# A change to a kernel

A Trainium2 kernel in Tile. Each change is traced through the code before it is run; then its result is given, and at the end why.

## The inputs

From the reference program:

~~~python
D_MODEL = 1024
BATCH = 1
SEQ = 512
DEPTH = 2
HEAD_DIM = 64
A_Q_HEADS = 8
A_KV_HEADS = 2
A_BLOCK = 128
WINDOW = 128
ROPE_THETA = 10000.0
B_HEADS = 8
GRID_W = 64
NA_MAX_KH = 8
NA_KW = 16
NA_QBLOCK_W = 16
NA_SPAN_W = 2 * NA_KW
A_Q_DIM = A_Q_HEADS * HEAD_DIM
A_KV_DIM = A_KV_HEADS * HEAD_DIM
B_DIM = B_HEADS * HEAD_DIM
ATTN_IN = A_Q_DIM + 2 * A_KV_DIM + 3 * B_DIM
ATTN_OUT = A_Q_DIM + B_DIM
SSM_D_INNER = 2 * D_MODEL
SSM_HEAD_DIM = 64
SSM_HEADS = SSM_D_INNER // SSM_HEAD_DIM
SSM_GROUPS = 8
SSM_STATE = 128
SSM_CONV = 5
SSM_CHUNK = 128
SSM_CONV_DIM = SSM_D_INNER + 2 * SSM_GROUPS * SSM_STATE
SSM_IN = SSM_D_INNER + SSM_CONV_DIM + 2 * SSM_HEADS
D_FF = 4 * D_MODEL
DN_ALPHA = (2 * DEPTH) ** 0.25
DN_BETA = (8 * DEPTH) ** -0.25
LN_EPS = 1e-5
RMS_EPS = 1e-5
NEG_INF = -1e30
N_ATTN_LAYERS = (DEPTH + 1) // 2
N_SSM_LAYERS = DEPTH // 2
kernel_name = "hybrid_window_natten_ssd_encoder"
_drawn_inputs = setup_inputs
def setup_inputs(seed: int = 0) -> dict:
    key = jax.random.key(seed)
    ks = jax.random.split(key, 20)
    f32 = jnp.float32
    nrm = lambda k, shp, sc: jax.random.normal(k, shp, f32) * sc
    dt0 = jnp.exp(jax.random.uniform(ks[9], (N_SSM_LAYERS, 2 * SSM_HEADS), f32,
                                     jnp.log(1e-3), jnp.log(1e-1)))
    return {
        "x": nrm(ks[0], (BATCH, SEQ, D_MODEL), 1.0),
        "attn_w_in": nrm(ks[1], (N_ATTN_LAYERS, D_MODEL, ATTN_IN), D_MODEL ** -0.5),
        "attn_sink": nrm(ks[2], (N_ATTN_LAYERS, A_Q_HEADS), 1.0),
        "attn_rpb": nrm(ks[3], (N_ATTN_LAYERS, B_HEADS, 2 * NA_MAX_KH - 1, 2 * NA_KW - 1), 0.1),
        "attn_w_out": nrm(ks[4], (N_ATTN_LAYERS, ATTN_OUT, D_MODEL), ATTN_OUT ** -0.5 * DN_BETA),
        "ssm_w_in": nrm(ks[5], (N_SSM_LAYERS, D_MODEL, SSM_IN), D_MODEL ** -0.5),
        "ssm_conv_w": nrm(ks[6], (N_SSM_LAYERS, SSM_CONV, SSM_CONV_DIM), SSM_CONV ** -0.5),
        "ssm_conv_b": nrm(ks[7], (N_SSM_LAYERS, SSM_CONV_DIM), 0.02),
        "ssm_dt_bias": dt0 + jnp.log(-jnp.expm1(-dt0)),
        "ssm_A_log": jnp.log(jax.random.uniform(ks[10], (N_SSM_LAYERS, 2, SSM_HEADS), f32, 1.0, 16.0)),
        "ssm_D": 1.0 + nrm(ks[11], (N_SSM_LAYERS, SSM_HEADS), 0.05),
        "ssm_norm_w": 1.0 + nrm(ks[12], (N_SSM_LAYERS, SSM_D_INNER), 0.05),
        "ssm_w_out": nrm(ks[13], (N_SSM_LAYERS, SSM_D_INNER, D_MODEL), SSM_D_INNER ** -0.5 * DN_BETA),
        "mlp_w1": nrm(ks[14], (DEPTH, D_MODEL, D_FF), D_MODEL ** -0.5),
        "mlp_w2": nrm(ks[15], (DEPTH, D_FF, D_MODEL), D_FF ** -0.5 * DN_BETA),
        "ln1_g": 1.0 + nrm(ks[16], (DEPTH, D_MODEL), 0.05),
        "ln1_b": nrm(ks[17], (DEPTH, D_MODEL), 0.02),
        "ln2_g": 1.0 + nrm(ks[18], (DEPTH, D_MODEL), 0.05),
        "ln2_b": nrm(ks[19], (DEPTH, D_MODEL), 0.02),
    }
def setup_inputs(seed=0):
    import zlib
    import numpy as np
    out = dict(_drawn_inputs(seed))
    spreads = {}
    factors = {'attn_sink': 8.0,
     'attn_rpb': 8.0,
     'ssm_conv_b': 5.224,
     'ssm_D': 6.158,
     'ssm_norm_w': 3.328}
    for name, (base, spread) in spreads.items():
        noise = np.random.default_rng([zlib.crc32(name.encode()), seed]).standard_normal(out[name].shape)
        drawn = base * np.exp(spread * noise) if base else spread * noise
        out[name] = __import__('jax').numpy.asarray(drawn.astype(out[name].dtype))
    for name, factor in factors.items():
        out[name] = (out[name] * factor).astype(out[name].dtype)
    return out
~~~

## The kernel

This version passes the check below. Parts that the changes do not touch are left out, as marked.

~~~python
from contextlib import ExitStack
import numpy as np
import concourse.bass as bass
import concourse.tile as tile
from concourse import mybir
from concourse._compat import with_exitstack
F32 = mybir.dt.float32
F32R = mybir.dt.float32r
AF = mybir.ActivationFunctionType
ALU = mybir.AluOpType
PSUM = bass.MemoryType.PSUM
DRAM = bass.MemoryType.DRAM
P = 128
T = 512
D = 1024
NT = T // P
KD = D // P
NEG = -1.0e30
ALPHA = 4.0 ** 0.25
LN_EPS = 1e-5
RMS_EPS = 1e-5
QSCALE = 0.125
G = 8
NA_START = (0, 8, 24, 32)
NA_TYPE = (0, 1, 1, 2)
NA_OFF = (16, 8, 0)
LN_EXP_SET = "natural_log_exp_and_others"
_INS = [
# ... lines 29 to 32 left out
class Weights:
    def __init__(self, nc, pool, sources, ahead):
        self.nc = nc
        self.pools = [pool]
        self.ahead = ahead
        self.sources = sources
        self.ready = []
        self.turn = 0
        self.at = 0
    def prepare(self):
# ... lines 43 to 50 left out
        raw = pool.tile([P, 1024], F32, name="w_raw")
        hi = pool.tile([P, 1024], F32R, name="w_hi")
        lo = pool.tile([P, 1024], F32R, name="w_lo")
# ... lines 54 to 57 left out
    def next(self):
        while len(self.ready) < self.ahead + 1 and self.at < len(self.sources):
            self.prepare()
        return self.ready.pop(0)
class Slots:
    def __init__(self, pool):
        self.pool = pool
    def hi(self, dtype=F32R):
        return self.pool.tile([P, T], dtype, name="hi")
    def lo(self, dtype=F32R):
        return self.pool.tile([P, T], dtype, name="lo")
@with_exitstack
def tile_encoder_trunk(ctx: ExitStack, tc: tile.TileContext, a: dict, out: bass.AP, stop=None):
    nc = tc.nc
    PE, ACT, DVE, POOL = nc.tensor, nc.scalar, nc.vector, nc.gpsimd
    const = ctx.enter_context(tc.tile_pool(name="const", bufs=1))
    slots_a = Slots(ctx.enter_context(tc.tile_pool(name="slots_a", bufs=8)))
    slots_b = Slots(ctx.enter_context(tc.tile_pool(name="slots_b", bufs=8)))
    w_pool = ctx.enter_context(tc.tile_pool(name="w", bufs=4))
    dram = ctx.enter_context(tc.tile_pool(name="scratch", bufs=1, space=DRAM))
    mmps = ctx.enter_context(tc.tile_pool(name="mmps", bufs=4, space=PSUM))
    def mm_bank():
        t = mmps.tile([P, 512], F32, name="mm")
        return t
    def banks_of(stack, counts):
        pools = {n: stack.enter_context(tc.tile_pool(name=f"ps_{n}", bufs=c, space=PSUM))
                 for n, c in counts.items()}
        def bank(name):
            return pools[name].tile([P, 512], F32, name=name)
        return bank
    def bc(ap, shape):
        return ap.broadcast_to(shape)
    sources = []
# ... lines 91 to 103 left out
    ident = const.tile([P, P], F32)
    trif = const.tile([P, P], F32)
    trib = const.tile([P, P], F32)
    half = const.tile([P, 1], F32)
    xh = [slots_a.hi() for _ in range(KD)]
    xl = [slots_a.lo() for _ in range(KD)]
    xT_view = a["xT"].rearrange("(k p) t -> k p t", p=P)
    weights.prepare()
    with tc.tile_pool(name="xload", bufs=KD) as xload:
        for k in range(KD):
            raw = xload.tile([P, T], F32, name="xraw")
# ... lines 115 to 121 left out
    ones = const.tile([P, P], F32)
    DVE.memset(ones, 1.0)
    def split3(ps, lhs_h, lhs_l, rhs_h, rhs_l, first, last):
        PE.matmul(ps, lhs_h, rhs_h, start=first, stop=False)
        PE.matmul(ps, lhs_h, rhs_l, start=False, stop=False)
        PE.matmul(ps, lhs_l, rhs_h, start=False, stop=last)
    def project(ps, chunk, xh, xl, cols=slice(0, T), m=P):
        wh = chunk[0][:, :KD * m].rearrange("p (k m) -> p k m", k=KD)
        wl = chunk[1][:, :KD * m].rearrange("p (k m) -> p k m", k=KD)
        for k in range(KD):
            split3(ps[:m, cols], wh[:, k, :], wl[:, k, :], xh[k][:, cols], xl[k][:, cols],
                   k == 0, k == KD - 1)
    def project_halves(n, xh, xl, m=P):
        chunks = [weights.next() for _ in range(n)]
        banks = [mm_bank() for _ in range(n)]
        for hf in range(2):
            for ck, ps in zip(chunks, banks):
                project(ps, ck, xh, xl, slice(hf * 256, hf * 256 + 256), m)
        return banks
    def split_out(src, hi, lo):
        ACT.activation(hi, src, AF.Copy)
        DVE.tensor_tensor(lo, src, hi.bitcast(F32), op=ALU.subtract)
    class Main:
        def __init__(self, stack, li, load_from, x_slots, h_slots):
            self.x_slots, self.h_slots = x_slots, h_slots
            self.res_pool = stack.enter_context(tc.tile_pool(name=f"res{li}", bufs=1))
            self.w2 = None
            self.tmp = stack.enter_context(tc.tile_pool(name=f"lntmp{li}", bufs=2))
            self.lnp = stack.enter_context(tc.tile_pool(name=f"lnp{li}", bufs=1))
            self.bank = banks_of(stack, {"b": 2, "t": 2})
            self.res = [self.res_pool.tile([P, D], F32, name=f"res{t}") for t in range(NT)]
            for t in range(NT):
                nc.sync.dma_start(out=self.res[t], in_=load_from[t * P:(t + 1) * P, :])
        def more_weights(self, bufs):
            self.w2_ctx = tc.tile_pool(name="w2", bufs=bufs)
            weights.pools = [w_pool, self.w2_ctx.__enter__()]
            weights.turn = 0
        def fewer_weights(self):
            weights.pools = [w_pool]
            self.w2_ctx.__exit__(None, None, None)
        def load_ln(self, row):
            self.g = self.lnp.tile([P, D], F32, name="ln_g")
            self.b = self.lnp.tile([P, D], F32, name="ln_b")
            nc.sync.dma_start(out=self.g, in_=a["ln"][2 * row:2 * row + 1, :].partition_broadcast(P))
            nc.sync.dma_start(out=self.b, in_=a["ln"][2 * row + 1:2 * row + 2, :].partition_broadcast(P))
        def sweep(self, yh, yl, scale_res, finish):
            n = len(yh)
            for hf in range(2):
# ... lines 170 to 182 left out
                for t in range(NT):
# ... lines 184 to 195 left out
                    if finish is not None:
                        if hf == 0:
                            if t == 0:
                                self.stats = [self.tmp.tile([P, 2, 6], F32, name=f"stats{i}")
# ... lines 200 to 204 left out
        def norm(self, t):
            mv = self.tmp.tile([P, 2], F32, name="mv")
            DVE.bn_aggr(mv, self.stats[t])
            ve = self.tmp.tile([P, 1], F32, name="ve")
            DVE.tensor_scalar(ve, mv[:, 1:2], LN_EPS, None, op0=ALU.add)
            rstd = self.tmp.tile([P, 1], F32, name="rstd")
            POOL.tensor_tensor(rstd, ve, half, op=ALU.pow)
            shift = self.tmp.tile([P, 1], F32, name="shift")
            DVE.scalar_tensor_tensor(shift, mv[:, 0:1], -1.0, rstd, op0=ALU.mult, op1=ALU.mult)
            for hf in range(2):
                cols = slice(hf * 512, hf * 512 + 512)
                r = self.res[t][:, cols]
                u = self.tmp.tile([P, 512], F32, name="ln_u")
# ... lines 218 to 223 left out
        def new_xT(self):
            self.xh = [self.x_slots.hi() for _ in range(KD)]
            self.xl = [self.x_slots.lo() for _ in range(KD)]
        def transpose(self, t):
            ts = slice(t * P, t * P + P)
            for kk in range(KD // 4):
                ps = self.bank("t")
                for j in range(4):
                    k = kk * 4 + j
                    PE.transpose(ps[:, j * P:j * P + P], self.res[t][:, k * P:k * P + P], ident)
                for j in range(4):
                    k = kk * 4 + j
                    ACT.activation(self.xh[k][:, ts], ps[:, j * P:j * P + P], AF.Copy)
                    DVE.tensor_tensor(self.xl[k][:, ts], ps[:, j * P:j * P + P],
                                      self.xh[k][:, ts].bitcast(F32), op=ALU.subtract)
        def mlp(self, layer, finish):
            xh, xl = self.xh, self.xl
            for q in range(4):
                hh, hl = [], []
                def act(ps):
                    r = self.tmp.tile([P, T], F32, name="relu")
                    s = self.tmp.tile([P, T], F32, name="sq")
                    h1, h2 = self.h_slots.hi(), self.h_slots.lo()
                    ACT.activation(r, ps, AF.Relu)
                    ACT.activation(h1, r, AF.Square)
                    DVE.tensor_tensor(s, r, r, op=ALU.mult)
                    DVE.tensor_tensor(h2, s, h1.bitcast(F32), op=ALU.subtract)
                    hh.append(h1)
                    hl.append(h2)
# ... lines 253 to 264 left out
    def attention(stack):
        ap = stack.enter_context(tc.tile_pool(name="att", bufs=1))
        wk = stack.enter_context(tc.tile_pool(name="attw", bufs=2))
        bank = banks_of(stack, {"o": 1, "s": 2, "t": 1})
        cos = ap.tile([P, T], F32)
        sin = ap.tile([P, T], F32)
        amask = ap.tile([P, 384], F32)
        nmask = ap.tile([P, 3, 32], F32)
        sink = ap.tile([P, 8], F32)
        nsink = ap.tile([P, 8], F32)
# ... lines 275 to 280 left out
        def rope(ps):
            sw = wk.tile([P, T], F32, name="sw", bufs=1)
            for q, s in enumerate((1, 0, 3, 2)):
                ACT.activation(sw[32 * q:32 * q + 32, :], ps[32 * s:32 * s + 32, :], AF.Copy)
            r = wk.tile([P, T], F32, name="rot", bufs=1)
            DVE.tensor_tensor(r, ps, cos, op=ALU.mult)
            POOL.tensor_tensor(sw, sw, sin, op=ALU.mult)
            DVE.tensor_tensor(r, r, sw, op=ALU.add)
            return r
        def stack_q(src):
            res = []
            for e in range(2):
                s = slice(64 * e, 64 * e + 64)
                o = slice(64 - 64 * e, 128 - 64 * e)
                st = wk.tile([P, T], F32R, name="qst", bufs=4)
                ACT.activation(st[s, :], src[s, :], AF.Copy, scale=QSCALE)
                DVE.scalar_tensor_tensor(st[o, :], src[s, :], QSCALE, st[s, :].bitcast(F32),
                                         op0=ALU.mult, op1=ALU.subtract)
                res.append(st)
            return res
        def stack_k(src, e):
            s = slice(64 * e, 64 * e + 64)
            o = slice(64 - 64 * e, 128 - 64 * e)
            kh = wk.tile([P, T], F32R, name="kh", bufs=4)
            kl = wk.tile([P, T], F32R, name="kl", bufs=4)
            ACT.activation(kh[s, :], src[s, :], AF.Copy)
            ACT.activation(kh[o, :], src[s, :], AF.Copy)
            DVE.tensor_tensor(kl[s, :], src[s, :], kh[s, :].bitcast(F32), op=ALU.subtract)
            DVE.tensor_tensor(kl[o, :], src[s, :], kh[s, :].bitcast(F32), op=ALU.subtract)
            return kh, kl
        def proj():
            ps = mm_bank()
            project(ps, weights.next(), xh, xl)
            return ps
        ops = []
        def finish_pair(o_ps):
            h1, h2 = slots_b.hi(), slots_b.lo()
            split_out(o_ps, h1, h2)
            ops.append((h1, h2))
        vb_d = dram.tile([T, 512], F32, name="vb_d")
        banks = [mm_bank() for _ in range(NT)]
# ... lines 322 to 334 left out
        vj = [ap.tile([P, 2, 512], F32, name=f"vj{j}") for j in range(4)]
# ... lines 336 to 345 left out
        vaT = wk.tile([P, T], F32, name="vaT", bufs=1)
# ... lines 347 to 350 left out
        va = ap.tile([P, NT, P], F32)
        ACT.activation(va.rearrange("p c d -> p (c d)"), v_ps, AF.Copy)
        def attend_a(pair):
# ... lines 354 to 357 left out
            for n in range(NT):
# ... lines 359 to 362 left out
                rm = wk.tile([P, 2], F32, name="rm", bufs=4)
                sm = []
                for e in range(2):
# ... lines 366 to 368 left out
                    s = wk.tile([P, 384], F32, name="s", bufs=4)
# ... lines 370 to 373 left out
                nm = wk.tile([P, 2], F32, name="nm", bufs=4)
                DVE.scalar_tensor_tensor(nm, rm, -1.0, nsink[:, hs], op0=ALU.mult, op1=ALU.min)
                es = wk.tile([P, 2], F32, name="es", bufs=4)
                DVE.tensor_tensor(es, sink[:, hs], nm, op=ALU.add)
                ACT.activation(es, es, AF.Exp)
                den = wk.tile([P, 2], F32, name="den", bufs=4)
# ... lines 380 to 382 left out
                rc = wk.tile([P, 2], F32, name="rc", bufs=4)
# ... lines 384 to 386 left out
                for e in range(2):
                    POOL.tensor_tensor(sm[e][:, :w], sm[e][:, :w], bc(rc[:, e:e + 1], [P, w]), op=ALU.mult)
                    t_ps = bank("t")
                    for i in range(len(blocks)):
                        PE.transpose(t_ps[:, i * P:i * P + P], sm[e][:, i * P:i * P + P], ident)
                    pt = wk.tile([P, 512], F32, name="pt", bufs=4)
                    ACT.activation(pt[:, :w], t_ps[:, :w], AF.Copy)
                    pts.append(pt)
                for i, b in enumerate(blocks):
                    for e in range(2):
                        PE.matmul(o_ps[64 * e:64 * e + 64, n * P:n * P + P], va[:, b, kv:kv + 64],
                                  pts[e][:, i * P:i * P + P], start=(i == 0), stop=(i == len(blocks) - 1))
            finish_pair(o_ps)
        for pair in range(4):
            attend_a(pair)
        def attend_b(pair):
# ... lines 403 to 405 left out
            qb = wk.tile([P, T], F32, name="rot", bufs=1)
# ... lines 407 to 410 left out
            for e in range(2):
                raw = wk.tile([P, 8, 48], F32, name="rpb", bufs=2)
                nc.sync.dma_start(out=raw.rearrange("p r w -> p (r w)"), in_=a["rpb"][2 * pair + e])
                row = []
                for ty in range(3):
                    bt = wk.tile([P, 8, 32], F32, name=f"bias{ty}", bufs=2)
                    POOL.tensor_tensor(bt, raw[:, :, NA_OFF[ty]:NA_OFF[ty] + 32],
                                       bc(nmask[:, ty:ty + 1, :], [P, 8, 32]), op=ALU.add)
                    row.append(bt)
                bias.append(row)
            o_ps = bank("o")
            o_v = o_ps.rearrange("p (r c) -> p r c", c=64)
            for j in range(4):
                s_ps = bank("s")
                rm = wk.tile([P, 2], F32, name="rm", bufs=4)
                nm = wk.tile([P, 2], F32, name="nm", bufs=4)
                den = wk.tile([P, 2], F32, name="den", bufs=4)
                rc = wk.tile([P, 2], F32, name="rc", bufs=4)
                s = wk.tile([P, 512], F32, name="sb", bufs=3)
                for e in range(2):
                    kh, kl = ks[e]
                    q_ap = qs[e][:, j * P:j * P + P]
                    es = slice(256 * e, 256 * e + 256)
                    for i, kk in enumerate((kh, kl)):
                        PE.matmul(s_ps[:, es], q_ap,
                                  kk.rearrange("p (r c) -> p r c", c=64)[:, :, NA_START[j]:NA_START[j] + 32],
                                  start=(i == 0), stop=(i == 1))
                    DVE.tensor_tensor_reduce(
                        s[:, es], s_ps[:, es], bias[e][NA_TYPE[j]].rearrange("p r c -> p (r c)"),
                        1.0, NEG, ALU.add, ALU.max, rm[:, e:e + 1])
                DVE.tensor_scalar(nm, rm, -1.0, None, op0=ALU.mult)
                for e in range(2):
                    es = slice(256 * e, 256 * e + 256)
                    ACT.activation(s[:, es], s[:, es], AF.Exp, bias=nm[:, e:e + 1], accum_out=den[:, e:e + 1])
                DVE.reciprocal(rc, den)
                POOL.tensor_tensor(s.rearrange("p (e k) -> p e k", e=2), s.rearrange("p (e k) -> p e k", e=2),
                                   bc(rc.unsqueeze(2), [P, 2, 256]), op=ALU.mult)
                t_ps = bank("t")
                for i in range(4):
                    PE.transpose(t_ps[:, i * P:i * P + P], s[:, i * P:i * P + P], ident)
                pt = wk.tile([P, 512], F32, name="pt", bufs=4)
                ACT.activation(pt, t_ps, AF.Copy)
                for kt in range(2):
                    for e in range(2):
                        h = 2 * pair + e
                        PE.matmul(o_v[64 * e:64 * e + 64, :, 16 * j:16 * j + 16],
                                  vj[j][:, kt, 64 * h:64 * h + 64],
                                  pt[:, 256 * e + kt * P:256 * e + kt * P + P],
                                  start=(kt == 0), stop=(kt == 1))
            finish_pair(o_ps)
        for pair in range(4):
            attend_b(pair)
        return [o[0] for o in ops], [o[1] for o in ops]
    def ssd(stack, xh, xl):
        sp = stack.enter_context(tc.tile_pool(name="ssd", bufs=1))
        wk = stack.enter_context(tc.tile_pool(name="ssdw", bufs=2))
        bank = banks_of(stack, {"y": 2, "aux": 2})
        cw = sp.tile([P, 32, 5], F32)
        cb_ = sp.tile([P, 32], F32)
        dsk = sp.tile([P, 16], F32)
        nw = sp.tile([P, 16], F32)
        dtb = sp.tile([64, 1], F32)
        alog = sp.tile([64, 1], F32)
        nc.sync.dma_start(out=cw, in_=a["conv_w"].rearrange("p (i k) -> p i k", k=5))
        nc.sync.dma_start(out=cb_, in_=a["conv_b"])
        nc.sync.dma_start(out=dsk, in_=a["d_skip"])
        nc.sync.dma_start(out=nw, in_=a["norm_w"])
        nc.sync.dma_start(out=dtb, in_=a["dt_bias"])
        nc.sync.dma_start(out=alog, in_=a["a_log"])
        reps = sp.tile([P, 1], F32)
        DVE.memset(reps, RMS_EPS)
        dt_tok = sp.tile([P, NT, 64], F32)
        ac_tok = sp.tile([P, NT, 64], F32)
        wdec = sp.tile([P, NT, 64], F32)
        cdec = sp.tile([P, 2, 2, 32], F32)
        ac_d = dram.tile([64, T], F32, name="ac_d")
        def dt_part(ps):
            def tmp(shape=(64, T)):
                t = wk.tile([P, T], F32, name="cv", bufs=10)
                return t[:shape[0], :shape[1]]
            u = tmp()
            ACT.activation(u, ps[:64, :], AF.Identity, bias=dtb)
            e = tmp()
            DVE.scalar_tensor_tensor(e, u, -1.0, u, op0=ALU.mult, op1=ALU.max)
            ACT.activation(e, e, AF.Exp, scale=-1.0)
            w = tmp()
            DVE.tensor_scalar(w, e, 1.0, None, op0=ALU.add)
            d = tmp()
            DVE.scalar_tensor_tensor(d, w, -1.0, e, op0=ALU.add, op1=ALU.subtract)
            rw = tmp()
            DVE.reciprocal(rw, w)
            DVE.tensor_tensor(d, d, rw, op=ALU.mult)
            ACT.activation(w, w, AF.Ln)
            DVE.tensor_tensor(w, w, d, op=ALU.subtract)
            dt = e
            DVE.scalar_tensor_tensor(dt, u, 0.0, w, op0=ALU.max, op1=ALU.add)
            an = sp.tile([64, 1], F32)
            ACT.activation(an, alog, AF.Exp)
            DVE.tensor_scalar(an, an, -1.0, None, op0=ALU.mult)
            at = tmp()
            DVE.tensor_scalar(at, dt, an, None, op0=ALU.mult)
            dps, aps = bank("aux"), bank("aux")
            for c in range(NT):
                PE.transpose(dps[:, c * 64:c * 64 + 64], dt[:, c * P:c * P + P], ident[:64, :64])
                PE.transpose(aps[:, c * 64:c * 64 + 64], at[:, c * P:c * P + P], ident[:64, :64])
            DVE.tensor_copy(dt_tok.rearrange("p c h -> p (c h)"), dps[:, :256])
            a_tok = tmp((P, 256)).rearrange("p (c h) -> p c h", c=NT)
            DVE.tensor_copy(a_tok.rearrange("p c h -> p (c h)"), aps[:, :256])
            cps = bank("aux")
            for c in range(NT):
                cs = slice(c * P, c * P + P)
                PE.matmul(cps[0:32, cs], a_tok[:, c, 0:32], trif, start=True, stop=True)
                PE.matmul(cps[32:64, cs], a_tok[:, c, 32:64], trib, start=True, stop=True)
            acT = tmp()
            ACT.activation(acT, cps[:64, :], AF.Copy)
            nc.sync.dma_start(out=ac_d, in_=acT)
            tps = bank("aux")
            for c in range(NT):
                PE.transpose(tps[:, c * 64:c * 64 + 64], acT[:, c * P:c * P + P], ident[:64, :64])
            DVE.tensor_copy(ac_tok.rearrange("p c h -> p (c h)"), tps[:, :256])
            ops_ = bank("aux")
            PE.matmul(ops_[:, :256], ones, a_tok.rearrange("p c h -> p (c h)"), start=True, stop=True)
            wd = wdec.rearrange("p c h -> p (c h)")
            DVE.tensor_tensor(wd, ops_[:, :256], ac_tok.rearrange("p c h -> p (c h)"), op=ALU.subtract)
            ACT.activation(wd, wd, AF.Exp)
            DVE.tensor_tensor(wd, wd, dt_tok.rearrange("p c h -> p (c h)"), op=ALU.mult)
            tot = ops_[:, :256].rearrange("p (c d h) -> p c d h", d=2, h=32)
            for s in range(2):
                ACT.activation(cdec[:, s, 0, :], tot[:, 1 + s, 0, :], AF.Exp)
                ACT.activation(cdec[:, s, 1, :], tot[:, 2 - s, 1, :], AF.Exp)
        def conv(ps, i):
            acc = wk.tile([P, T], F32, name="cv", bufs=10)
            ACT.activation(acc, ps, AF.Identity, bias=cb_[:, i:i + 1], scale=cw[:, i, 2:3])
            for k, lo_o, lo_i, n in ((0, 2, 0, T - 2), (1, 1, 0, T - 1), (3, 0, 1, T - 1), (4, 0, 2, T - 2)):
                DVE.scalar_tensor_tensor(acc[:, lo_o:lo_o + n], ps[:, lo_i:lo_i + n], cw[:, i, k:k + 1],
                                         acc[:, lo_o:lo_o + n], op0=ALU.mult, op1=ALU.add)
            ACT.activation(acc, acc, AF.Silu)
            return acc
        y_tiles = []
        def group(g, first):
            if first:
                banks = project_halves(4, xh, xl)
            else:
                banks = [None] * 4
            tiles = []
            for i, col in enumerate((16 + g, 24 + g, 2 * g, 2 * g + 1)):
                ps = banks[i]
                if ps is None:
                    ps = mm_bank()
                    project(ps, weights.next(), xh, xl)
                tiles.append(conv(ps, col))
            bt, ct, xs0, xs1 = tiles
            xs = (xs0, xs1)
            zs = []
            for i in range(2):
                ps = mm_bank()
                project(ps, weights.next(), xh, xl)
                z = wk.tile([P, T], F32, name="cv", bufs=10)
                ACT.activation(z, ps, AF.Silu)
                zs.append(z)
            cps = bank("aux")
            for c in range(NT):
                cs = slice(c * P, c * P + P)
                PE.matmul(cps[:, cs], bt[:, cs], ct[:, cs], start=True, stop=True)
            cbl = wk.tile([P, NT, P], F32, name="cbl", bufs=1)
            cbu = wk.tile([P, NT, P], F32, name="cbu", bufs=1)
            cps_v = cps.rearrange("p (c l) -> p c l", c=NT)
            DVE.tensor_tensor(cbl, cps_v, bc(trif.unsqueeze(1), [P, NT, P]), op=ALU.mult)
            DVE.tensor_tensor(cbu, cps_v, bc(trib.unsqueeze(1), [P, NT, P]), op=ALU.mult)
            def to_tok(src, name):
                ps = bank("aux")
                for c in range(NT):
                    PE.transpose(ps[:, c * P:c * P + P], src[:, c * P:c * P + P], ident)
                t = wk.tile([P, NT, P], F32, name=name, bufs=1)
                ACT.activation(t.rearrange("p c f -> p (c f)"), ps, AF.Copy)
                return t
            b_tok = to_tok(bt, "btok")
            x_tok = [to_tok(xs[j], f"xtok{j}") for j in range(2)]
            xw = {}
            for j in range(2):
                for d in range(2):
                    t = wk.tile([P, 3, 2, 64], F32, name=f"xw{j}{d}", bufs=1)
                    hd = 32 * d + 4 * g + 2 * j
                    DVE.tensor_tensor(t, x_tok[j][:, d:d + 3, :].rearrange("p c (h e) -> p c h e", h=2),
                                      bc(wdec[:, d:d + 3, hd:hd + 2].unsqueeze(3), [P, 3, 2, 64]), op=ALU.mult)
                    xw[j, d] = t
            prev = []
            for s in range(3):
                ps = bank("aux")
                for d in range(2):
                    c = s if d == 0 else 3 - s
                    for j in range(2):
                        PE.matmul(ps[:, d * 256 + j * P:d * 256 + j * P + P], b_tok[:, c, :],
                                  xw[j, d][:, c - d, :, :].rearrange("p h e -> p (h e)"),
                                  start=True, stop=True)
                pv = wk.tile([P, 2, 4, 64], F32, name=f"pv{s}", bufs=1)
                pf = pv.rearrange("p d h e -> p (d h e)")
                if s == 0:
                    ACT.activation(pf, ps, AF.Copy)
                else:
                    POOL.tensor_tensor(pv, prev[-1],
                                       bc(cdec[:, s - 1, :, 4 * g:4 * g + 4].unsqueeze(3), [P, 2, 4, 64]),
                                       op=ALU.mult)
                    DVE.tensor_tensor(pf, pf, ps, op=ALU.add)
                prev.append(pv)
            ms, css = [], []
            for h in range(4):
                hf = 4 * g + h
                r = wk.tile([P, 2, T], F32, name="r", bufs=2)
                for d in range(2):
                    nc.sync.dma_start(out=r[:, d, :],
                                      in_=ac_d[32 * d + hf:32 * d + hf + 1, :].partition_broadcast(P))
                t1 = wk.tile([P, NT, P], F32, name="t1", bufs=2)
                t2 = wk.tile([P, NT, P], F32, name="t2", bufs=2)
                full = [P, NT, P]
                POOL.tensor_tensor(t1, r[:, 0, :].rearrange("p (c l) -> p c l", c=NT),
                                   bc(ac_tok[:, :, hf:hf + 1], full), op=ALU.subtract)
                POOL.tensor_tensor(t2, r[:, 1, :].rearrange("p (c l) -> p c l", c=NT),
                                   bc(ac_tok[:, :, 32 + hf:33 + hf], full), op=ALU.subtract)
                DVE.tensor_tensor(t1, t1, t2, op=ALU.min)
                ACT.activation(t1, t1, AF.Exp)
                m = wk.tile([P, NT, P], F32, name="m", bufs=3)
                POOL.tensor_tensor(m, cbl, bc(dt_tok[:, :, hf:hf + 1], full), op=ALU.mult)
                POOL.tensor_tensor(t2, cbu, bc(dt_tok[:, :, 32 + hf:33 + hf], full), op=ALU.mult)
                DVE.tensor_tensor(m, m, t2, op=ALU.add)
                POOL.tensor_tensor(m, m, t1, op=ALU.mult)
                ms.append(m)
                cs_ = wk.tile([P, 2, 384], F32, name="cs", bufs=3)
                ACT.activation(cs_[:, 0, :], r[:, 0, P:T], AF.Exp)
                ACT.activation(cs_[:, 1, :], r[:, 1, 0:384], AF.Exp)
                POOL.tensor_tensor(cs_[:, 0, :], cs_[:, 0, :], ct[:, P:T], op=ALU.mult)
                POOL.tensor_tensor(cs_[:, 1, :], cs_[:, 1, :], ct[:, 0:384], op=ALU.mult)
                css.append(cs_)
                if h % 2 == 0:
                    continue
                j = h // 2
                yps = bank("y")
                for c in range(NT):
                    cs = slice(c * P, c * P + P)
                    for e in range(2):
                        rows = slice(64 * e, 64 * e + 64)
                        PE.matmul(yps[rows, cs], x_tok[j][:, c, 64 * e:64 * e + 64], ms[2 * j + e][:, c, :],
                                  start=True, stop=False)
                    steps = []
                    if c > 0:
                        steps.append((0, c - 1, c - 1))
                    if c < 3:
                        steps.append((1, 2 - c, c))
                    for i, (d, s, cc) in enumerate(steps):
                        for e in range(2):
                            rows = slice(64 * e, 64 * e + 64)
                            PE.matmul(yps[rows, cs], prev[s][:, d, 2 * j + e, :],
                                      css[2 * j + e][:, d, cc * P:cc * P + P],
                                      start=False, stop=(i == len(steps) - 1))
                y = slots_b.hi(F32) if g < 4 else slots_b.lo(F32)
                DVE.scalar_tensor_tensor(y, xs[j], dsk[:, 2 * g + j:2 * g + j + 1], yps,
                                         op0=ALU.mult, op1=ALU.add)
                DVE.tensor_tensor(y, y, zs[j], op=ALU.mult)
                y_tiles.append(y)
            y0, y1 = y_tiles[-2:]
            q0 = wk.tile([P, T], F32, name="q0", bufs=1)
            q1 = wk.tile([P, T], F32, name="q1", bufs=1)
            ACT.activation(q0, y0, AF.Square)
            ACT.activation(q1, y1, AF.Square)
            POOL.tensor_tensor(q0, q0, q1, op=ALU.add)
            rps = bank("y")
            PE.matmul(rps, ones, q0, start=True, stop=True)
            ACT.activation(q1, rps, AF.Ln, bias=reps, scale=1.0 / 256.0)
            ACT.activation(q1, q1, AF.Exp, scale=-0.5)
            for j, y in enumerate((y0, y1)):
                DVE.scalar_tensor_tensor(y, y, nw[:, 2 * g + j:2 * g + j + 1], q1, op0=ALU.mult, op1=ALU.mult)
        dt_ps = project_halves(1, xh, xl, 64)[0]
        dt_part(dt_ps)
        for g in range(G):
            group(g, g == 0)
        return y_tiles
    def out_rows(t):
        return out[t * P:(t + 1) * P, :]
    with ExitStack() as st:
        yh, yl = attention(st)
    x2_d = dram.tile([T, D], F32, name="x2_d")
    with ExitStack() as st:
# ... lines 693 to 696 left out
        def fin0(t):
            main.norm(t)
            main.transpose(t)
        main.sweep(yh, yl, True, fin0)
        if stop == "attn":
            for t in range(NT):
                nc.sync.dma_start(out=out_rows(t), in_=main.res[t])
            main.fewer_weights()
            return
        old = main.xh, main.xl
        def fin1(t):
            if t == 0:
                main.new_xT()
            main.norm(t)
            nc.sync.dma_start(out=x2_d[t * P:(t + 1) * P, :], in_=main.res[t])
            if stop == "mlp0":
                nc.sync.dma_start(out=out_rows(t), in_=main.res[t])
                return
            main.transpose(t)
        main.mlp(0, fin1)
        main.fewer_weights()
        if stop == "mlp0":
            return
    with ExitStack() as st:
        ys = ssd(st, main.xh, main.xl)
    with ExitStack() as st:
        main = Main(st, 1, x2_d, slots_b, slots_a)
        main.load_ln(2)
        main.more_weights(2)
        yp = tc.tile_pool(name="yh", bufs=1)
        ypool = yp.__enter__()
        yh, yl = [], []
        for i, y in enumerate(ys):
            h1 = ypool.tile([P, T], F32R, name=f"yh{i}")
            ACT.activation(h1, y, AF.Copy)
            l1 = slots_a.hi() if i < 8 else slots_a.lo()
            DVE.tensor_tensor(l1, y, h1.bitcast(F32), op=ALU.subtract)
            yh.append(h1)
            yl.append(l1)
        main.new_xT()
        def fin2(t):
            main.norm(t)
            main.transpose(t)
        main.sweep(yh, yl, True, fin2)
        yp.__exit__(None, None, None)
        if stop == "ssm":
            for t in range(NT):
                nc.sync.dma_start(out=out_rows(t), in_=main.res[t])
            main.fewer_weights()
            return
        def fin3(t):
            main.norm(t)
            nc.sync.dma_start(out=out_rows(t), in_=main.res[t])
        main.fewer_weights()
        main.more_weights(4)
        main.mlp(1, fin3)
        main.fewer_weights()
def _f1(w):
    k, n = w.shape
    return np.ascontiguousarray(
        w.reshape(k // P, P, n // P, P).transpose(2, 1, 0, 3).reshape(n // P, P, k))
def _f2(w):
    k, n = w.shape
    return np.ascontiguousarray(
        w.reshape(k // 256, 2, P, n // 512, 512).transpose(3, 0, 2, 1, 4).reshape(-1, P, 1024))
def _constants():
# ... lines 763 to 765 left out
    inv = 10000.0 ** (-(d % half) / half)
    ang = inv[:, None] * np.arange(T)[None, :]
    cos = np.cos(ang)
    sin = np.sin(ang) * np.where(d < half, -1.0, 1.0)[:, None]
    q, k = i[:, None], i[None, :]
    amask = np.concatenate([np.where(k >= q, 0.0, NEG), np.zeros((P, P)), np.where(k <= q, 0.0, NEG)], 1)
    qc = (i % 16)[:, None]
    kk = np.arange(32)[None, :]
    nm = []
    for j in (0, 1, 3):
        c = 16 * j + qc
        kc = NA_START[j] + kk
        cs = np.clip(c - 8, 0, 48)
        nm.append(np.where((kc >= cs) & (kc < cs + 16), 0.0, NEG))
    f = lambda v: np.ascontiguousarray(v, dtype=np.float32)
    return {
        "c_ident": f(np.eye(P)), "c_cos": f(cos), "c_sin": f(sin), "c_amask": f(amask),
        "c_nmask": f(np.concatenate(nm, 1)), "c_trif": f(k >= q), "c_trib": f(k <= q),
# ... lines 784 to 824 left out
def kernel(**inputs):
# ... lines 826 to 830 left out
    for name in _INS:
        arr = lay[name]
        arrays[f"in_{name}_dram"] = arr
        aps[name] = nc.dram_tensor(f"in_{name}_dram", arr.shape, mybir.dt.from_np(arr.dtype),
                                   kind="ExternalInput").ap()
    out = nc.dram_tensor("out_0_dram", (T, D), F32, kind="ExternalOutput").ap()
# ... lines 837 to 841 left out
~~~

## The check

Each version is built for the chip and then run in the instruction-level simulator with its race detector on. The run must end, and the outputs must be finite and agree with the reference within bounds. A version can fail by a data race, a semaphore race, a deadlock, NaN or inf, wrong values, a read of memory that it has not written, or a refusal by the build. The simulator fills memory that was never written with NaN and refuses most reads of bytes that still belong to an earlier tile. Tile gives a tile its slot at its first write; tiles of one tag take their slots in the order in which the code first writes them, while other ready work may be reordered; a deadlock over slots is found when the kernel is built.

## Change 1, to the kernel above

~~~diff
--- before.py
+++ after.py
@@ -486,7 +486,7 @@
         ac_d = dram.tile([64, T], F32, name="ac_d")
         def dt_part(ps):
             def tmp(shape=(64, T)):
-                t = wk.tile([P, T], F32, name="cv", bufs=10)
+                t = wk.tile([P, T], F32, name="xs", bufs=4)
                 return t[:shape[0], :shape[1]]
             u = tmp()
             ACT.activation(u, ps[:64, :], AF.Identity, bias=dtb)
@@ -538,36 +538,65 @@
             for s in range(2):
                 ACT.activation(cdec[:, s, 0, :], tot[:, 1 + s, 0, :], AF.Exp)
                 ACT.activation(cdec[:, s, 1, :], tot[:, 2 - s, 1, :], AF.Exp)
-        def conv(ps, i):
-            acc = wk.tile([P, T], F32, name="cv", bufs=10)
+        def conv(ps, i, name, bufs):
+            acc = wk.tile([P, T], F32, name=name, bufs=bufs)
             ACT.activation(acc, ps, AF.Identity, bias=cb_[:, i:i + 1], scale=cw[:, i, 2:3])
             for k, lo_o, lo_i, n in ((0, 2, 0, T - 2), (1, 1, 0, T - 1), (3, 0, 1, T - 1), (4, 0, 2, T - 2)):
                 DVE.scalar_tensor_tensor(acc[:, lo_o:lo_o + n], ps[:, lo_i:lo_i + n], cw[:, i, k:k + 1],
                                          acc[:, lo_o:lo_o + n], op0=ALU.mult, op1=ALU.add)
             ACT.activation(acc, acc, AF.Silu)
             return acc
+        full = [P, NT, P]
         y_tiles = []
-        def group(g, first):
-            if first:
-                banks = project_halves(4, xh, xl)
-            else:
-                banks = [None] * 4
+        def inputs(g):
+            banks = project_halves(4, xh, xl) if g == 0 else [None] * 4
             tiles = []
-            for i, col in enumerate((16 + g, 24 + g, 2 * g, 2 * g + 1)):
+            for i, (col, name, bufs) in enumerate(((16 + g, "bt", 2), (24 + g, "ct", 2),
+                                                   (2 * g, "xs", 4), (2 * g + 1, "xs", 4))):
                 ps = banks[i]
                 if ps is None:
                     ps = mm_bank()
                     project(ps, weights.next(), xh, xl)
-                tiles.append(conv(ps, col))
-            bt, ct, xs0, xs1 = tiles
-            xs = (xs0, xs1)
-            zs = []
+                tiles.append(conv(ps, col, name, bufs))
             for i in range(2):
                 ps = mm_bank()
                 project(ps, weights.next(), xh, xl)
-                z = wk.tile([P, T], F32, name="cv", bufs=10)
+                z = wk.tile([P, T], F32, name="z", bufs=4)
                 ACT.activation(z, ps, AF.Silu)
-                zs.append(z)
+                tiles.append(z)
+            return tiles
+        def decays(g):
+            es, rs = [], []
+            for h in range(4):
+                hf = 4 * g + h
+                r = wk.tile([P, 2, T], F32, name="r", bufs=2)
+                for d in range(2):
+                    nc.sync.dma_start(out=r[:, d, :],
+                                      in_=ac_d[32 * d + hf:32 * d + hf + 1, :].partition_broadcast(P))
+                e = wk.tile([P, NT, P], F32, name="e", bufs=5)
+                t = wk.tile([P, NT, P], F32, name="tb", bufs=2)
+                POOL.tensor_tensor(e, r[:, 0, :].rearrange("p (c l) -> p c l", c=NT),
+                                   bc(ac_tok[:, :, hf:hf + 1], full), op=ALU.subtract)
+                POOL.tensor_tensor(t, r[:, 1, :].rearrange("p (c l) -> p c l", c=NT),
+                                   bc(ac_tok[:, :, 32 + hf:33 + hf], full), op=ALU.subtract)
+                DVE.tensor_tensor(e, e, t, op=ALU.min)
+                ACT.activation(e, e, AF.Exp)
+                es.append(e)
+            for j in range(2):
+                r2 = wk.tile([P, 2, 384], F32, name="r2", bufs=2)
+                for d in range(2):
+                    for q in range(2):
+                        row = 32 * d + 4 * g + 2 * j + q
+                        c0 = P - P * d
+                        nc.sync.dma_start(out=r2[64 * q:64 * q + 64, d, :],
+                                          in_=ac_d[row:row + 1, c0:c0 + 384].partition_broadcast(64))
+                ACT.activation(r2, r2, AF.Exp)
+                rs.append(r2)
+            return es, rs
+        def mix(g, tiles, dec):
+            bt, ct, xs0, xs1, z0, z1 = tiles
+            xs, zs = (xs0, xs1), (z0, z1)
+            es, rs = dec
             cps = bank("aux")
             for c in range(NT):
                 cs = slice(c * P, c * P + P)
@@ -575,8 +604,8 @@
             cbl = wk.tile([P, NT, P], F32, name="cbl", bufs=1)
             cbu = wk.tile([P, NT, P], F32, name="cbu", bufs=1)
             cps_v = cps.rearrange("p (c l) -> p c l", c=NT)
-            DVE.tensor_tensor(cbl, cps_v, bc(trif.unsqueeze(1), [P, NT, P]), op=ALU.mult)
-            DVE.tensor_tensor(cbu, cps_v, bc(trib.unsqueeze(1), [P, NT, P]), op=ALU.mult)
+            DVE.tensor_tensor(cbl, cps_v, bc(trif.unsqueeze(1), full), op=ALU.mult)
+            DVE.tensor_tensor(cbu, cps_v, bc(trib.unsqueeze(1), full), op=ALU.mult)
             def to_tok(src, name):
                 ps = bank("aux")
                 for c in range(NT):
@@ -584,8 +613,8 @@
                 t = wk.tile([P, NT, P], F32, name=name, bufs=1)
                 ACT.activation(t.rearrange("p c f -> p (c f)"), ps, AF.Copy)
                 return t
+            x_tok = [to_tok(xs[j], f"xtok{j}") for j in range(2)]
             b_tok = to_tok(bt, "btok")
-            x_tok = [to_tok(xs[j], f"xtok{j}") for j in range(2)]
             xw = {}
             for j in range(2):
                 for d in range(2):
@@ -613,76 +642,61 @@
                                        op=ALU.mult)
                     DVE.tensor_tensor(pf, pf, ps, op=ALU.add)
                 prev.append(pv)
-            ms, css = [], []
-            for h in range(4):
-                hf = 4 * g + h
-                r = wk.tile([P, 2, T], F32, name="r", bufs=2)
+            ys = []
+            for j in range(2):
+                ms = []
+                for h in (2 * j, 2 * j + 1):
+                    hf = 4 * g + h
+                    m = wk.tile([P, NT, P], F32, name="m", bufs=3)
+                    t = wk.tile([P, NT, P], F32, name="tu", bufs=2)
+                    POOL.tensor_tensor(m, cbl, bc(dt_tok[:, :, hf:hf + 1], full), op=ALU.mult)
+                    POOL.tensor_tensor(t, cbu, bc(dt_tok[:, :, 32 + hf:33 + hf], full), op=ALU.mult)
+                    DVE.tensor_tensor(m, m, t, op=ALU.add)
+                    POOL.tensor_tensor(m, m, es[h], op=ALU.mult)
+                    ms.append(m)
                 for d in range(2):
-                    nc.sync.dma_start(out=r[:, d, :],
-                                      in_=ac_d[32 * d + hf:32 * d + hf + 1, :].partition_broadcast(P))
-                t1 = wk.tile([P, NT, P], F32, name="t1", bufs=2)
-                t2 = wk.tile([P, NT, P], F32, name="t2", bufs=2)
-                full = [P, NT, P]
-                POOL.tensor_tensor(t1, r[:, 0, :].rearrange("p (c l) -> p c l", c=NT),
-                                   bc(ac_tok[:, :, hf:hf + 1], full), op=ALU.subtract)
-                POOL.tensor_tensor(t2, r[:, 1, :].rearrange("p (c l) -> p c l", c=NT),
-                                   bc(ac_tok[:, :, 32 + hf:33 + hf], full), op=ALU.subtract)
-                DVE.tensor_tensor(t1, t1, t2, op=ALU.min)
-                ACT.activation(t1, t1, AF.Exp)
-                m = wk.tile([P, NT, P], F32, name="m", bufs=3)
-                POOL.tensor_tensor(m, cbl, bc(dt_tok[:, :, hf:hf + 1], full), op=ALU.mult)
-                POOL.tensor_tensor(t2, cbu, bc(dt_tok[:, :, 32 + hf:33 + hf], full), op=ALU.mult)
-                DVE.tensor_tensor(m, m, t2, op=ALU.add)
-                POOL.tensor_tensor(m, m, t1, op=ALU.mult)
-                ms.append(m)
-                cs_ = wk.tile([P, 2, 384], F32, name="cs", bufs=3)
-                ACT.activation(cs_[:, 0, :], r[:, 0, P:T], AF.Exp)
-                ACT.activation(cs_[:, 1, :], r[:, 1, 0:384], AF.Exp)
-                POOL.tensor_tensor(cs_[:, 0, :], cs_[:, 0, :], ct[:, P:T], op=ALU.mult)
-                POOL.tensor_tensor(cs_[:, 1, :], cs_[:, 1, :], ct[:, 0:384], op=ALU.mult)
-                css.append(cs_)
-                if h % 2 == 0:
-                    continue
-                j = h // 2
+                    ops_ = bank("y")
+                    for i in range(3):
+                        c = i + 1 - d
+                        s = c - 1 if d == 0 else 2 - c
+                        PE.matmul(ops_[:, i * P:i * P + P],
+                                  prev[s][:, d, 2 * j:2 * j + 2, :].rearrange("p h e -> p (h e)"),
+                                  ct[:, c * P:c * P + P], start=True, stop=True)
+                    DVE.tensor_tensor(rs[j][:, d, :], ops_[:, :384], rs[j][:, d, :], op=ALU.mult)
                 yps = bank("y")
                 for c in range(NT):
                     cs = slice(c * P, c * P + P)
                     for e in range(2):
-                        rows = slice(64 * e, 64 * e + 64)
-                        PE.matmul(yps[rows, cs], x_tok[j][:, c, 64 * e:64 * e + 64], ms[2 * j + e][:, c, :],
-                                  start=True, stop=False)
-                    steps = []
-                    if c > 0:
-                        steps.append((0, c - 1, c - 1))
-                    if c < 3:
-                        steps.append((1, 2 - c, c))
-                    for i, (d, s, cc) in enumerate(steps):
-                        for e in range(2):
-                            rows = slice(64 * e, 64 * e + 64)
-                            PE.matmul(yps[rows, cs], prev[s][:, d, 2 * j + e, :],
-                                      css[2 * j + e][:, d, cc * P:cc * P + P],
-                                      start=False, stop=(i == len(steps) - 1))
+                        PE.matmul(yps[64 * e:64 * e + 64, cs], x_tok[j][:, c, 64 * e:64 * e + 64],
+                                  ms[e][:, c, :], start=True, stop=True)
                 y = slots_b.hi(F32) if g < 4 else slots_b.lo(F32)
                 DVE.scalar_tensor_tensor(y, xs[j], dsk[:, 2 * g + j:2 * g + j + 1], yps,
                                          op0=ALU.mult, op1=ALU.add)
+                POOL.tensor_tensor(y[:, P:], y[:, P:], rs[j][:, 0, :], op=ALU.add)
+                POOL.tensor_tensor(y[:, :384], y[:, :384], rs[j][:, 1, :], op=ALU.add)
                 DVE.tensor_tensor(y, y, zs[j], op=ALU.mult)
-                y_tiles.append(y)
-            y0, y1 = y_tiles[-2:]
+                ys.append(y)
             q0 = wk.tile([P, T], F32, name="q0", bufs=1)
             q1 = wk.tile([P, T], F32, name="q1", bufs=1)
-            ACT.activation(q0, y0, AF.Square)
-            ACT.activation(q1, y1, AF.Square)
+            ACT.activation(q0, ys[0], AF.Square)
+            ACT.activation(q1, ys[1], AF.Square)
             POOL.tensor_tensor(q0, q0, q1, op=ALU.add)
             rps = bank("y")
             PE.matmul(rps, ones, q0, start=True, stop=True)
             ACT.activation(q1, rps, AF.Ln, bias=reps, scale=1.0 / 256.0)
             ACT.activation(q1, q1, AF.Exp, scale=-0.5)
-            for j, y in enumerate((y0, y1)):
+            for j, y in enumerate(ys):
                 DVE.scalar_tensor_tensor(y, y, nw[:, 2 * g + j:2 * g + j + 1], q1, op0=ALU.mult, op1=ALU.mult)
+            y_tiles.extend(ys)
         dt_ps = project_halves(1, xh, xl, 64)[0]
         dt_part(dt_ps)
+        tiles = inputs(0)
+        dec = decays(0)
         for g in range(G):
-            group(g, g == 0)
+            mix(g, tiles, dec)
+            if g + 1 < G:
+                dec = decays(g + 1)
+                tiles = inputs(g + 1)
         return y_tiles
     def out_rows(t):
         return out[t * P:(t + 1) * P, :]
~~~

### Trace

1. The hunks in order.
 - `dt_part.tmp`: tag `cv`, 10 slots, becomes tag `xs`, 4 slots, each [128,512] F32 (2 KiB).
 - `conv` takes a tag: `bt` 2, `ct` 2, `xs` 4. The z tiles become tag `z`, 4 slots. Tag `cv` disappears.
 - `group` splits into `inputs(g)`, `decays(g)` and `mix(g, tiles, dec)`. New tags: `e` 5, `tb` 2, `r2` 2 (3 KiB each), `tu` 2. Tags `t1`, `t2` and `cs` go.
 - `to_tok` order: x before b.
 - The inter-chunk term moves from accumulation in `yps` to separate `ops_` banks of tag `y`. These are scaled by `rs` on DVE and added to `y` on POOL.
 - The driver loop runs `inputs(0)`, `decays(0)`, then mix, decays and inputs per group.

2. Space. The removed tags are cv 20, t1 4, t2 4 and cs 9 KiB, 37 in all. The added ones are xs 8, bt 4, ct 4, z 8, e 10, tb 4, r2 6 and tu 4, 48 in all. The growth is 11 KiB, so a total is worth forming.
 - The slots pools take 2 x 16 x 2048 = 65536.
 - Weights take 3 tags x 4 x 4096 = 49152.
 - const takes 4 x 512 + 32 = 2080.
 - `sp`: cw 640, cb 128, dsk 64, nw 64, four [.,1] tiles at 32 = 128, three 1024 = 3072, cdec 512. Sum 4608.
 - `wk` in KiB: xs 8, bt 4, ct 4, z 8, r 8, e 10, tb 4, r2 6, cbl+cbu 4, xtok 4, btok 2, xw 6, pv 6, m 6, tu 4, q 4. Sum 88 = 90112.
 - Total 211488. The Trainium skill's SBUF page gives about 208 KiB usable. The printed tiles fit with about 1,300 bytes over, but `prepare` is partly left out. No refusal for space follows from these lines.

3. `dt_part` under four slots. First writes on tag `xs`, in code order: `u` (Identity of `ps`), `e` (STT of u), `w` (`DVE.tensor_scalar(w, e, 1.0, ...)`), `d` (`DVE.scalar_tensor_tensor(d, w, -1.0, e, ...)`), `rw` (`DVE.reciprocal(rw, w)`), `at`, `a_tok`, `acT`. `dt = e` takes no new tile. The first four fill all four slots. Question: may any of them be released before the fifth, `rw`, is first written?
 - `u` is read by `DVE.scalar_tensor_tensor(dt, u, 0.0, w, ...)`, which comes after the subtraction `w - d`.
 - `e` is the destination of that same instruction, and is then read by `at` and the transposes.
 - `w` is read by the reciprocal itself, then by `AF.Ln` and by the subtraction.
 - `d` is read and rewritten by `DVE.tensor_tensor(d, d, rw, op=ALU.mult)`, which needs `rw`.
 None is free without `rw`.

4. Can reordering open a slot? Releasing `u` needs the dt instruction. That needs the final `w`, which needs `w - d`, hence `d*rw`, hence `rw` written. Releasing `d` needs the same subtraction. Releasing `w` needs the reciprocal itself, which writes `rw`. Releasing `e` needs `at`, after dt. All four chains pass through the write of `rw`, so any ready-order gives the same cycle. A fifth slot is not available either: `name="xs"` with `bufs=4` is the tag, and `conv` passes the same 4. With `cv` at 10, all eight temporaries had room at once. The cycle is closed and does not depend on timing.

5. PSUM in `mix`. Tag `y` has two banks. Per j the sequence is `ops_` for d=0, `ops_` for d=1, then `yps`; after both j comes `rps`. Each `ops_` ends its use at one DVE multiply, whose other input `rs[j]` comes from `r2` earlier. `yps` ends at the y STT. The third allocation waits only for the first multiply, and that needs nothing later. Each group in `ops_` is closed with `start=True, stop=True` before the next column range, so a cleared bit harms no open sum. The tag closes.

6. Arithmetic of the moved term. For d=0: i=0..2 gives c=1,2,3 and s=0,1,2. For d=1: c=0,1,2 and s=2,1,0. The old `steps` had (0, c-1) and (1, 2-c), which matches. The output partitions are (h,e) of `prev[s][:, d, 2*j:2*j+2, :]`, 128 wide.
 `r2` has row `32d+4g+2j+q` on partitions 64q..64q+63, and columns from 128 (d=0) or 0 (d=1), 384 long, so its last column is 511 or 383. The additions go to `y[:, P:]` and `y[:, :384]`. The decay scales a column of `ct`, so it commutes with the contraction over state. Values agree.

7. Operands. The DVE multiply reads one PSUM tensor, `ops_`, and one SBUF tensor, `rs`. The POOL additions read `y` and `rs`, both in SBUF. No POOL instruction touches PSUM. `r2` is filled by four DMAs over both halves and both d before the Exp, and Tile orders those by the tile's writers. `ac_d` is stored in `dt_part`, ahead of `decays(0)`.

8. Other tags across groups. `decays(g+1)` is written after `mix(g)`. With `e` at 5, group 1's second e tile needs `es[0]` of group 0, last read by m's multiply, already issued; `r2` at 2 needs `rs[0]`, last read by POOL's second add. `inputs(g+1)` puts two more `xs` tiles beside two old ones, and `bt`, `ct` and `z` likewise have room for two groups. `tu` and `m` are consumed per j. These rotate without a cycle; the waits only shorten overlap.

9. Verdict. Space is tight but fits on the printed lines, and the new mixing term reads as correct. The deciding fault lies in the smallest hunk: five `dt_part` temporaries are live together on a tag of four slots, and `DVE.reciprocal(rw, w)` cannot get its slot while every holder's last use lies downstream of it, or is that instruction itself. It is met when the kernel is built, on every schedule. The forecast is a deadlock over slots.

Verdict before the run: it deadlocks (chance of passing: 2 in 100).

### Result

The version deadlocked.

~~~text
DeadlockException: Deadlock detected!
Tile xs_5285 (needed by I-5286, InstReciprocal from kernel.py::501) is waiting for a slot of tag 'xs' (without tag= or offset=, a tile's tag is its name) of pool 'ssdw' (bufs=4); all of that tag's slots are held by xs_5276, xs_5278, xs_5281, xs_5283.
Tile mm_6042 (needed by I-6049, InstMatmult from kernel.py::125) is waiting for a slot of tag 'mm' (without tag= or offset=, a tile's tag is its name) of pool 'mmps' (bufs=4); all of that tag's slots are held by mm_5362, mm_5363, mm_5966, mm_6004.
Tile w_hi_6077 (needed by I-6080, InstActivation from kernel.py::55) is waiting for a slot of tag 'w_hi' (without tag= or offset=, a tile's tag is its name) of pool 'w' (bufs=4); all of that tag's slots are held by w_hi_5930, w_hi_5968, w_hi_6006, w_hi_6044.
Tile w_raw_6415 (needed by I-6418, InstDMACopy from kernel.py::54) is waiting for a slot of tag 'w_raw' (without tag= or offset=, a tile's tag is its name) of pool 'w' (bufs=4); all of that tag's slots are held by w_raw_6076, w_raw_6301, w_raw_6339, w_raw_6377.
If the tiles on a line above must be live at the same time, raise bufs= for their tag or give some of them another tag.
  line 851, in kernel: with tile.TileContext(nc) as tc:
~~~

## Trying a fix

Step 3 found it: `xs_5285` is `rw`, and holders `xs_5276`, `xs_5278`, `xs_5281`, `xs_5283` are `u`, `e`, `w`, `d`. The other lines likely queue behind. A repair needs five slots without new space: tag `e` has five of 2 KiB, idle until `decays(0)`.

~~~diff
--- before.py
+++ after.py
@@ -487,5 +487,5 @@
         def dt_part(ps):
             def tmp(shape=(64, T)):
-                t = wk.tile([P, T], F32, name="xs", bufs=4)
+                t = wk.tile([P, T], F32, name="e", bufs=5)
                 return t[:shape[0], :shape[1]]
             u = tmp()
~~~

The fifth slot admits `rw`. Its multiply then frees `rw`'s slot for `at`, and the `dt` instruction frees `u` and `w`, with `d` already free, for `a_tok` and `acT`. The first `decays(0)` tiles wait only for work in `dt_part`. The total stays 211488 bytes, about 1,300 under the limit on printed lines. The remaining risk is a space shortage or a second fault in `mix` that the deadlock hid; neither is apparent, so a pass is likely. Chance of passing: 87 in 100.

The patched version passed the check.

The pass confirms that tag `e` with five slots holds the temporaries of `dt_part` and that no second deadlock was hidden; the patched version was not run on a chip. The patch cures the fault and keeps every tag's slot count. The `e` tiles of `decays(0)` take over the slots of those temporaries. That a repair needs five slots holds only for `dt_part` as written: the value in `e` is last read by the write of `d`, so `rw` could instead be written into the tile of `e` within four slots, which was not run. It does not prove other tag assignments.

## Why change 1 failed

The rule that decides the case is that a tile keeps its slot until its last accessor is done, so a wait for a slot is circular when every holder's last use is the waiting write or depends on it. It comes from the Tile model; the message shows the waiting write and the holders, not their last uses. Before the change, `bufs=10` on tag `cv` had room for all eight temporaries.

On a chip. The build stops while the instructions are being ordered, so no program exists and nothing reaches a chip.

The trace in hindsight. Steps 3 and 4 decided it: four holders, and the write of `rw` at or upstream of every release.

Step 8's account of the rotation and step 6's arithmetic are not settled by the failing run, but the patched version leaves `decays` and `mix` unchanged and passed in the simulator. Step 2 depended on `prepare`, partly left out; the pass with the same slot counts shows that the space sufficed.

To carry over. When temporaries are moved to a tag with fewer slots, list all tiles of that tag in order of first write and check, at each one beyond the slot count, whether some holder's last use can come before that write.
